# Start-up reordering of the encoder layer: x transposes between the modulation matmuls, the u-projection weights loaded in halves, the rotary tables built later

A Trainium2 kernel in raw Bass, reviewed for correctness before it was run.

## The reference

~~~python
import jax, jax.numpy as jnp
from jax import lax
import numpy as np
D_MODEL = 1024
BATCH = 1
SEQ = 1024
DEPTH = 1
DEC_BATCH = 1
DEC_SEQ = 256
PAST_LEN = 128
D_MIX = D_MODEL
HEAD_DIM = 64
D_ATTN = D_MIX // 2
N_HEADS = D_ATTN // HEAD_DIM
N_KV_HEADS = 2
Q_PER_KV = N_HEADS // N_KV_HEADS
D_KV = N_KV_HEADS * HEAD_DIM
D_CONV = D_MIX - D_ATTN
CONV_WIDTH = 31
CONV_PAD = CONV_WIDTH // 2
D_IN = D_ATTN + 2 * D_KV + 2 * D_CONV
N_EXPERTS = 16
CAPACITY_FACTOR = 2
D_EXPERT = D_MODEL
GRID_W = 64
ROPE_THETA = 10000.0
ROPE_AXIS_DIM = HEAD_DIM // 2
Q_BLOCK = 128
EPS = 1e-6
kernel_name = "hybrid_conformer_axialgqa_ec_moe_encoder"
def rms_norm(x, g):
    xf = x.astype(jnp.float32)
    y = xf * lax.rsqrt(jnp.mean(xf * xf, axis=-1, keepdims=True) + EPS)
    return (y * g.astype(jnp.float32)).astype(x.dtype)
def layer_norm(x, g, b):
    xf = x.astype(jnp.float32)
    mu = jnp.mean(xf, axis=-1, keepdims=True)
    xc = xf - mu
    y = xc * lax.rsqrt(jnp.mean(xc * xc, axis=-1, keepdims=True) + EPS)
    return (y * g.astype(jnp.float32) + b.astype(jnp.float32)).astype(x.dtype)
def axial_rope_tables(s):
    n_rows = s // GRID_W
    rr, cc = jnp.meshgrid(jnp.arange(n_rows), jnp.arange(GRID_W), indexing='ij')
    row = rr.reshape(-1).astype(jnp.float32)
    col = cc.reshape(-1).astype(jnp.float32)
    inv = ROPE_THETA ** (-jnp.arange(0, ROPE_AXIS_DIM, 2, dtype=jnp.float32) / ROPE_AXIS_DIM)
    ang = jnp.concatenate([row[:, None] * inv, col[:, None] * inv], axis=-1)
    return jnp.cos(ang), jnp.sin(ang)
def apply_rope(x, cos, sin):
    xf = x.astype(jnp.float32)
    x1, x2 = xf[..., 0::2], xf[..., 1::2]
    c, s_ = cos[None, :, None, :], sin[None, :, None, :]
    out = jnp.stack([x1 * c - x2 * s_, x1 * s_ + x2 * c], axis=-1)
    return out.reshape(x.shape).astype(x.dtype)
def blocked_gqa_attention(q, k, v):
    b, s, _, d = q.shape
    nb = s // Q_BLOCK
    qb = q.reshape(b, nb, Q_BLOCK, N_KV_HEADS, Q_PER_KV, d).transpose(1, 0, 2, 3, 4, 5)
    scale = HEAD_DIM ** -0.5
    def one_block(qblk):
        sc = jnp.einsum('bqkgd,bskd->bkgqs', qblk, k).astype(jnp.float32) * scale
        p = jax.nn.softmax(sc, axis=-1)
        return jnp.einsum('bkgqs,bskd->bqkgd', p.astype(v.dtype), v)
    o = lax.map(one_block, qb)
    return o.transpose(1, 0, 2, 3, 4, 5).reshape(b, s, N_HEADS * d)
def conformer_conv(u, conv_w, conv_b, ln_g, ln_b):
    val, gate = jnp.split(u, 2, axis=-1)
    a = val * jax.nn.sigmoid(gate)
    y = lax.conv_general_dilated(a, conv_w, window_strides=(1,), padding=((CONV_PAD, CONV_PAD),),
                                 dimension_numbers=('NWC', 'WIO', 'NWC'), feature_group_count=D_CONV)
    y = layer_norm(y + conv_b, ln_g, ln_b)
    return jax.nn.silu(y)
def expert_choice_ffn(h, w_router, w_gate, w_up, w_down):
    b, s, d = h.shape
    t = h.reshape(-1, d)
    n = t.shape[0]
    cap = CAPACITY_FACTOR * n // N_EXPERTS
    aff = jax.nn.softmax((t @ w_router).astype(jnp.float32), axis=-1)
    g, idx = lax.top_k(aff.T, cap)
    xe = t[idx]
    hid = jax.nn.silu(jnp.einsum('ecd,edf->ecf', xe, w_gate)) * jnp.einsum('ecd,edf->ecf', xe, w_up)
    ye = jnp.einsum('ecf,efd->ecd', hid, w_down) * g[..., None].astype(t.dtype)
    out = jnp.zeros_like(t).at[idx.reshape(-1)].add(ye.reshape(-1, d))
    return out.reshape(b, s, d)
def encoder_layer(x, c, ada_w, ada_b, norm_mix, w_in, q_norm, k_norm, conv_w, conv_b,
                  conv_ln_g, conv_ln_b, w_out, norm_ffn, w_router, w_gate, w_up, w_down):
    b, s, _ = x.shape
    mod = jax.nn.silu(c) @ ada_w + ada_b
    shift1, scale1, gate1, shift2, scale2, gate2 = [m[:, None, :] for m in jnp.split(mod, 6, axis=-1)]
    h = rms_norm(x, norm_mix) * (1 + scale1) + shift1
    z = h @ w_in
    q, k, v, u = jnp.split(z, [D_ATTN, D_ATTN + D_KV, D_ATTN + 2 * D_KV], axis=-1)
    cos, sin = axial_rope_tables(s)
    q = apply_rope(rms_norm(q.reshape(b, s, N_HEADS, HEAD_DIM), q_norm), cos, sin)
    k = apply_rope(rms_norm(k.reshape(b, s, N_KV_HEADS, HEAD_DIM), k_norm), cos, sin)
    v = v.reshape(b, s, N_KV_HEADS, HEAD_DIM)
    attn_out = blocked_gqa_attention(q, k, v)
    conv_out = conformer_conv(u, conv_w, conv_b, conv_ln_g, conv_ln_b)
    mix = jnp.concatenate([attn_out, conv_out], axis=-1) @ w_out
    x = x + gate1 * mix
    h2 = rms_norm(x, norm_ffn) * (1 + scale2) + shift2
    x = x + gate2 * expert_choice_ffn(h2, w_router, w_gate, w_up, w_down)
    return x
def setup_inputs(seed: int = 0) -> dict:
    key = jax.random.key(seed)
    ks = jax.random.split(key, 24)
    f32 = jnp.float32
    nrm = lambda k, shape, sc: jax.random.normal(k, shape, f32) * sc
    D = D_MODEL
    return {
        "x_prompt": nrm(ks[0], (BATCH, SEQ, D), 1.0),
        "x_sample": nrm(ks[1], (DEC_BATCH, DEC_SEQ, D), 1.0),
        "c_prompt": nrm(ks[2], (BATCH, D), 1.0),
        "c_sample": nrm(ks[3], (DEC_BATCH, D), 1.0),
        "ada_w": nrm(ks[4], (DEPTH, D, 6 * D), 0.5 * D ** -0.5),
        "ada_b": nrm(ks[5], (DEPTH, 6 * D), 0.02),
        "norm_mix": 1.0 + nrm(ks[6], (DEPTH, D), 0.05),
        "w_in": nrm(ks[7], (DEPTH, D, D_IN), D ** -0.5),
        "q_norm": 1.0 + nrm(ks[8], (DEPTH, HEAD_DIM), 0.05),
        "k_norm": 1.0 + nrm(ks[9], (DEPTH, HEAD_DIM), 0.05),
        "conv_w": nrm(ks[10], (DEPTH, CONV_WIDTH, 1, D_CONV), CONV_WIDTH ** -0.5),
        "conv_b": nrm(ks[11], (DEPTH, D_CONV), 0.02),
        "conv_ln_g": 1.0 + nrm(ks[12], (DEPTH, D_CONV), 0.05),
        "conv_ln_b": nrm(ks[13], (DEPTH, D_CONV), 0.02),
        "w_out": nrm(ks[14], (DEPTH, D_MIX, D), D_MIX ** -0.5),
        "norm_ffn": 1.0 + nrm(ks[15], (DEPTH, D), 0.05),
        "w_router": nrm(ks[16], (DEPTH, D, N_EXPERTS), D ** -0.5),
        "w_gate": nrm(ks[17], (DEPTH, N_EXPERTS, D, D_EXPERT), D ** -0.5),
        "w_up": nrm(ks[18], (DEPTH, N_EXPERTS, D, D_EXPERT), D ** -0.5),
        "w_down": nrm(ks[19], (DEPTH, N_EXPERTS, D_EXPERT, D), D_EXPERT ** -0.5),
    }
def reference(x_prompt, x_sample, c_prompt, c_sample, ada_w, ada_b, norm_mix, w_in, q_norm, k_norm,
              conv_w, conv_b, conv_ln_g, conv_ln_b, w_out, norm_ffn, w_router, w_gate, w_up, w_down):
    y_prompt = x_prompt
    y_sample = x_sample
    for l in range(DEPTH):
        p = (ada_w[l], ada_b[l], norm_mix[l], w_in[l], q_norm[l], k_norm[l], conv_w[l], conv_b[l],
             conv_ln_g[l], conv_ln_b[l], w_out[l], norm_ffn[l], w_router[l], w_gate[l], w_up[l], w_down[l])
        y_prompt = encoder_layer(y_prompt, c_prompt, *p)
        y_sample = encoder_layer(y_sample, c_sample, *p)
    return (y_prompt, y_sample)
_drawn_inputs = setup_inputs
def setup_inputs(seed=0):
    import zlib
    import numpy as np
    out = dict(_drawn_inputs(seed))
    spreads = {}
    factors = {'ada_b': 3.94,
     'norm_mix': 6.786,
     'q_norm': 8.0,
     'k_norm': 8.0,
     'conv_b': 8.0,
     'conv_ln_g': 7.046,
     'conv_ln_b': 8.0,
     'norm_ffn': 5.212}
    for name, (base, spread) in spreads.items():
        noise = np.random.default_rng([zlib.crc32(name.encode()), seed]).standard_normal(out[name].shape)
        drawn = base * np.exp(spread * noise) if base else spread * noise
        out[name] = __import__('jax').numpy.asarray(drawn.astype(out[name].dtype))
    for name, factor in factors.items():
        out[name] = (out[name] * factor).astype(out[name].dtype)
    return out
~~~

## The kernel before

This version passed the check below.

Parts that the change does not touch are left out, as marked.

~~~python
from contextlib import ExitStack
import numpy as np
import concourse.bass as bass
from concourse import mybir
F32 = mybir.dt.float32
F32R = mybir.dt.float32r
U32 = mybir.dt.uint32
ACT = mybir.ActivationFunctionType
ALU = mybir.AluOpType
AX = mybir.AxisListType
P = 128
D = 1024
KC = D // P
SP_TOK, SS_TOK = 1024, 256
TOK = SP_TOK + SS_TOK
NT = TOK // P
NPAIR = NT // 2
HD = 64
NH = 8
NKV = 2
QPK = NH // NKV
DA = NH * HD
DKV = NKV * HD
DC = D - DA
CC = DC // P
TAPS = 31
PAD = TAPS // 2
D_IN = DA + 2 * DKV + 2 * DC
NQKV = DA + 2 * DKV
NE = 16
CAP_P = 2 * SP_TOK // NE
CAP_S = 2 * SS_TOK // NE
CAP = CAP_P + CAP_S
EPS = 1e-6
LOWEST = -1.0
A_PROMPT = PAD
A_SAMPLE = PAD + SP_TOK + 2 * PAD
A_LEN = A_SAMPLE + SS_TOK + PAD
A_ROW = A_LEN + 4
C_SAMPLE = SP_TOK + 2 * PAD
SPANS = ((0, SP_TOK // 2), (SP_TOK // 2, SP_TOK // 2), (C_SAMPLE, SS_TOK))
SPAN = SP_TOK // 2
PROMPT_TILES = SP_TOK // P
STEP_TAPS = 2
assert STEP_TAPS * 2 * PROMPT_TILES >= TAPS
SHIFT1, SCALE1, GATE1, SHIFT2, SCALE2, GATE2 = (i * KC for i in range(6))
ADA_BLOCK = 512
STRIP = 32
ADA_SETS = ((SHIFT1, 4), (GATE1, 4), (SCALE2, 4))
ROW_C, ROW_NMIX, ROW_NFFN, ROW_CB, ROW_LG, ROW_LB, ROW_AB = 0, 16, 24, 32, 36, 40, 44
ROWS = ROW_AB + 48
def encoder_layer(nc, x_p, x_s, c_p, c_s, ada_w, ada_b, norm_mix, w_in, q_norm, k_norm, conv_w, conv_b,
                  ln_g, ln_b, w_out, norm_ffn, w_router, w_gate, w_up, w_down, rope_cos, rope_sin,
                  y_p, y_s):
    xn_p = nc.dram_tensor("xn_prompt", (SP_TOK, D), F32).ap()
    xn_s = nc.dram_tensor("xn_sample", (SS_TOK, D), F32).ap()
# ... lines 57 to 59 left out
    Z2 = Z1 + 81920
    Z3 = Z2 + 93184
    at = {"small": small}
    def put(name, shape, dt, offset):
        return nc.alloc_sbuf_tensor_at(name, shape, dt, offset=offset)
    def keep(name, shape, dt=F32):
        n = int(np.prod(shape[1:])) * 4
        t = put(name, shape, dt, at["small"])
        at["small"] += (n + 31) // 32 * 32
        assert at["small"] <= Z1
        return t
    ident = keep("ident", [P, P])
    ones = keep("ones", [P, P])
# ... lines 73 to 93 left out
    strip_no = keep("strip_no", [P, 1])
    smx = keep("smx", [P, 3, NT])
    mod_rows = keep("mod_rows", [P, ADA_BLOCK])
    rope_c = put("rope_c", [P, 8, 2, HD], F32, at["small"])
    rope_s = put("rope_s", [P, 8, 2, HD], F32, at["small"] + 4096)
    gate1_row = put("gate1_row", [P, 2, D], F32, at["small"])
    assert at["small"] + 8192 <= Z1, at["small"] + 8192 - Z1
    x_in = put("x_in", [P, 2, D], F32, Z1)
    h_t = put("h_t", [P, 2, KC, 2 * P], F32, Z1 + 8192)
    w_in_sb = put("w_in_sb", [P, KC, D_IN], F32, Z1 + 24576)
    ada = [put(f"ada{k}", [P, 4 * ADA_BLOCK], F32, Z2 + 8192 * k if k < KC - 1 else Z1 + 8192) for k in range(KC)]
    rows = put("rows", [ROWS, P], F32, Z3)
    taps_row = put("taps_row", [TAPS, DC], F32, Z3 + 512)
    gains = put("gains", [P, 2, HD], F32, Z3 + 2560)
    ngains = put("ngains", [P, 2, HD], F32, Z3 + 3072)
    cos_sb = put("cos_sb", [P, 8, HD // 2], F32, Z1 + 16384)
    sin_sb = put("sin_sb", [P, 8, HD // 2], F32, Z1 + 17408)
    q_st = put("q_st", [P, NT, NH, P], F32R, Z2)
    k_hi = put("k_hi", [P, NKV, TOK], F32R, Z2 + 40960)
    k_lo = put("k_lo", [P, NKV, TOK], F32R, Z2 + 51200)
    v_one = put("v_one", [P, NT, NKV, HD + 1], F32, Z2 + 61440)
    a_t = put("a_t", [P, CC, A_ROW], F32, Z2 + 71680)
    junk = put("junk", [P, D], F32, Z3 + 4096)
    qk = [put(f"qk{i}", [P, 10, HD], F32, Z3 + 8192 + 2560 * i) for i in range(2)]
    sq = put("sq", [P, 10, HD], F32, Z3 + 13312)
    rot1 = sq
    rot2 = put("rot2", [P, 10, HD], F32, Z3 + 15872)
    sig = put("sig", [P, 2, 2 * P], F32, Z3 + 18432)
    ada2_at = [Z1, Z1 + 8192] + [Z1 + 32768 + 8192 * i for i in range(KC - 2)]
    ada2 = [put(f"ada2_{k}", [P, 4 * ADA_BLOCK], F32, ada2_at[k]) for k in range(KC)]
    diag = [put(f"diag{i}", [P, 2, 4, P], F32, o) for i, o in enumerate((Z1 + 28672, Z3 + 16384))]
    c_t = [put(f"c_t{i}", [P, CC, n], F32, Z3 + 8192 * i) for i, (_, n) in enumerate(SPANS)]
    w_out_sb = put("w_out_sb", [P, KC, D], F32, Z1)
    probs = put("probs", [P, 2, SP_TOK], F32, Z1 + 32768)
# ... lines 128 to 142 left out
    mix_lo = put("mix_lo", [P, CC, TOK], F32R, Z1 + 57344)
    c_lo = [put(f"c_lo{i}", [P, CC, n], F32R, Z3 + 8192 * i) for i, (_, n) in enumerate(SPANS)]
    logits_t = put("logits_t", [NE, TOK], F32, Z2 + 81920)
    HALF = SP_TOK // 2
    HT = HALF // P
    LOW2 = 32
    RANKED = LOW2 + NE
    aff_h = put("aff_h", [P, HT, 3, NE], F32, Z2 + 87040)
    aff_r = put("aff_r", [P, SS_TOK // P, NE], F32, Z2 + 87808)
    aff_p = put("aff_p", [RANKED, HALF], F32, Z1 + 77824)
    flip = put("flip", [P, P], F32, Z3 + 20480)
    top_sb = put("top_sb", [P, 2, RANKED], F32, Z2 + 91648)
    from_low = put("from_low", [P, NE], F32, Z2 + 92032)
# ... lines 156 to 162 left out
    NPH = 3
    STREAM = NPH * KC
    RING = STREAM // 2
# ... lines 166 to 169 left out
    assert len(high) == RING
    xg_p = put("xg_p", [CAP_P, D], F32, Z3)
    xg_s = put("xg_s", [CAP_S, D], F32, Z3 + 4096)
    x_hi = put("x_hi", [P, KC, P], F32R, Z3 + 8192)
    x_full = put("x_full", [P, KC, P], F32, Z3 + 12288)
    x_lo = put("x_lo", [P, KC, P], F32R, Z3 + 12288)
    gate2_p = put("gate2_p", [P, D], F32, Z3 + 16384)
    hid = put("hid", [CAP_P, D], F32, Z2 + 65536)
    hid_hi = put("hid_hi", [P, KC, P], F32R, Z2 + 69632)
# ... lines 179 to 182 left out
    hs_t = put("hs_t", [P, KC, CAP_S], F32, Z2 + 82944)
    hid_s = put("hid_s", [2 * CAP_S, 2, D // 4], F32, Z2 + 83968)
    ye_s = put("ye_s", [P, D // 4], F32, Z2 + 86016)
    sil_s = put("sil_s", [P, 2, D // 4], F32, Z2 + 88064)
    gate2_s = put("gate2_s", [P, D // 4], F32, at["small"])
    with ExitStack() as ctx:
        two = [ctx.enter_context(nc.psum_tensor(f"banks{2 * i}", [P, 2, 512], F32)) for i in range(4)]
        def bank(k):
            return two[k // 2][:, k % 2, :]
        def sem(name):
            return ctx.enter_context(nc.semaphore(name))
        rows_loaded = sem("rows_loaded")
        gains_loaded = sem("gains_loaded")
        router_loaded = sem("router_loaded")
        ada_loaded = [sem(f"ada_loaded{k}") for k in range(KC // 2)]
        wu_loaded = sem("wu_loaded")
        wqkv_loaded = sem("wqkv_loaded")
        w_out_loaded = sem("w_out_loaded")
        x_loaded = sem("x_loaded")
        ident_made = sem("ident_made")
        fills_made = sem("fills_made")
        pad_made = sem("pad_made")
        cols_turned = sem("cols_turned")
        cols_ready = sem("cols_ready")
        silu_ready = sem("silu_ready")
        ada_used = sem("ada_used")
        rows_ready = sem("rows_ready")
        rows_copied = sem("rows_copied")
        rows_turned = sem("rows_turned")
        mod_ready = sem("mod_ready")
        scale_ready = sem("scale_ready")
        gains_scaled = sem("gains_scaled")
        tables_ready = sem("tables_ready")
        x_squared = sem("x_squared")
        x_root = sem("x_root")
# ... lines 218 to 343 left out
        def group(p):
            return 1 if p == NPAIR - 1 else 0
        def x_rows(p):
            src = x_s[0] if group(p) else x_p[0, 2 * P * p:2 * P * (p + 1), :]
            return src.rearrange("(a q) d -> q a d", q=P)
        def a_cols(p):
            return A_SAMPLE if group(p) else A_PROMPT + 2 * P * p
        def attention_phases():
            n = 0
# ... lines 353 to 357 left out
        STEPS = sum(ph[2] for ph in phases)
        HEADS_ALL = STEPS * QPK
# ... lines 360 to 365 left out
        def last_tile(i, l, first):
            j, t0, _, s0 = phases[i]
            if first:
                pj, pt0, pnt, _ = phases[i - 1]
                return s0 - 1, pt0 + pnt - 1, pj
            return l + (s0 - 1), l + (t0 - 1), j
        MEAN_BANK = (0, 1, 3)
        VAR_BANK = (1, 1, 3)
        def tile_parts(t_mix, t_c, q):
            o = P * (q % (SPAN // P))
            return t_mix[:, :, P * q:P * (q + 1)], t_c[q // (SPAN // P)][:, :, o:o + P]
        block = ctx.enter_context(nc.Block())
        @block.sync
        def _(sp):
            for r, src, n in ((ROW_C, c_p[0], KC), (ROW_C + KC, c_s[0], KC), (ROW_NMIX, norm_mix[0], KC),
                              (ROW_NFFN, norm_ffn[0], KC), (ROW_CB, conv_b[0], CC), (ROW_LG, ln_g[0], CC),
                              (ROW_LB, ln_b[0], CC), (ROW_AB, ada_b[0], 6 * KC)):
                sp.dma_start(rows[r:r + n, :], src.rearrange("(k q) -> k q", q=P)).then_inc(rows_loaded, 16)
            sp.dma_start(taps_row[:, :], conv_w[0, :, 0, :]).then_inc(rows_loaded, 16)
            ada_view = ada_w[0].rearrange("(k q) n -> k q n", q=P)
            def ada_cols(s):
                c, n = ADA_SETS[s]
                return slice(P * c, P * c + ADA_BLOCK * n)
            for k in range(KC):
                sp.dma_start(ada[k][:, :], ada_view[k, :, ada_cols(0)]).then_inc(ada_loaded[k // 2], 16)
                if k == 3:
                    sp.dma_start(x_in[:, :, :], x_rows(0)).then_inc(x_loaded, 16)
                    sp.dma_start(gains[:, 0, :], q_norm[0].partition_broadcast(P)).then_inc(gains_loaded, 16)
                    sp.dma_start(gains[:, 1, :], k_norm[0].partition_broadcast(P)).then_inc(gains_loaded, 16)
                    sp.dma_start(cos_sb[:, :, :], rope_cos.rearrange("(t q) i -> q t i", q=P)).then_inc(gains_loaded, 16)
                    sp.dma_start(sin_sb[:, :, :], rope_sin.rearrange("(t q) i -> q t i", q=P)).then_inc(gains_loaded, 16)
            w_view = w_in[0].rearrange("(k q) n -> q k n", q=P)
            sp.dma_start(w_in_sb[:, :, NQKV:], w_view[:, :, NQKV:]).then_inc(wu_loaded, 16)
            sp.dma_start(w_in_sb[:, :, 0:NQKV], w_view[:, :, 0:NQKV]).then_inc(wqkv_loaded, 16)
            sp.dma_start(router[:, :, :], w_router[0].rearrange("(k q) e -> q k e", q=P)).then_inc(router_loaded, 16)
            for p in range(1, NPAIR):
                n = turn_at["x", p - 1] + 3
                sp.wait_ge(t_ready[n % 2], n // 2 + 1)
                sp.dma_start(x_in[:, :, :], x_rows(p)).then_inc(x_loaded, 16)
            n = turn_at["x", NPAIR - 1] + 3
            sp.wait_ge(t_ready[n % 2], n // 2 + 1)
            sp.wait_ge(qkv_ready, 2 * NT - 4)
            for k in range(KC):
                if k == 2:
                    sp.wait_ge(qkv_ready, 2 * NT)
                sp.dma_start(ada2[k][:, :], ada_view[k, :, ada_cols(1)]).then_inc(ada_loaded[k // 2], 16)
            for k in range(KC):
                if k < KC - 1:
                    sp.wait_ge(ada_used, (KC - 1) + k + 1)
                else:
# ... lines 416 to 422 left out
            down_view = w_down[0].rearrange("e (k q) n -> e q k n", q=P)
            def load_gate_up(e, h, before=None):
                for i in range(KC // 2):
                    if before is not None:
                        sp.wait_ge(chunk_used, before + KC * h + 2 * i + 2)
                    pair = slice(2 * i, 2 * i + 2)
                    sp.dma_start(raw[h][:, pair, 0:D // 2], gate_view[e, h, :, pair, :]).then_inc(raw_loaded[2 * h + i // 2], 16)
                    sp.dma_start(raw[h][:, pair, D // 2:D], up_view[e, h, :, pair, :]).then_inc(raw_loaded[2 * h + i // 2], 16)
            def load_down(e, before=None):
                for i in range(KC // 2):
                    if before is not None:
                        sp.wait_ge(chunk_used, before + 2 * KC + 2 * i + 2)
                    pair = slice(2 * i, 2 * i + 2)
# ... lines 436 to 462 left out
        def _(pool):
# ... lines 464 to 502 left out
            def copy_q(n, h, t, head):
                if n is not None:
                    pool.wait_ge(scores_ready, n - 1)
                pool.tensor_copy(q_now[:, h % 2, :], q_st[:, t, head, :]).then_inc(q_copied, 1)
            j0, t0, _, _ = phases[0]
            copy_q(None, 0, t0, j0 * QPK)
            copy_q(None, 1, t0, j0 * QPK + 1)
            for i, (j, t0, nt, s0) in enumerate(phases):
                follow = (phases[i + 1][0], phases[i + 1][1]) if i + 1 < len(phases) else None
                def ahead(l, first, last):
                    n = (l + s0) * QPK
                    copy_q(n + 2, 2, l + t0, j * QPK + 2)
                    copy_q(n + 3, 3, l + t0, j * QPK + 3)
                    nxt = follow if last else (j, l + (t0 + 1))
                    if nxt is not None:
                        nj, tile = nxt
                        copy_q(n + 4, 0, tile, nj * QPK)
# ... lines 520 to 531 left out
            for i in range(2 * KC):
                pool.tensor_scalar(diag2[:, i, :], ident[:, :], mod[:, GATE2 + i % KC, i // KC:i // KC + 1], None,
                                   ALU.mult).then_inc(diag2_made, 1)
            def fetch(e, n):
# ... lines 536 to 538 left out
                pool.sem_inc(pool_steps, 1)
                pool.indirect_dma_start(xg_s[:, :], None, xn_s, bass.IndirectOffsetOnAxis(i_now[0:CAP_S, 1:2], axis=0)).then_inc(gathered_s, 16)
                pool.indirect_dma_start(xg_p[:, :], None, xn_p, bass.IndirectOffsetOnAxis(i_now[:, 0:1], axis=0)).then_inc(gathered_p, 16)
            pool.wait_ge(top_ready, 5)
            pool.wait_ge(fills_made, 6)
# ... lines 544 to 549 left out
            def expert(e, more):
# ... lines 551 to 558 left out
                pool.sem_inc(pool_steps, 1)
                pool.indirect_dma_start(y_s_strips, bass.IndirectOffsetOnAxis(i_now[:, 3:4], axis=0), ye_s[:, :], None,
                                        compute_op=ALU.add).then_inc(scattered, 16)
                pool.wait_ge(y_p_ready, e + 2)
                pool.sem_inc(pool_steps, 1)
                pool.indirect_dma_start(y_p[0], bass.IndirectOffsetOnAxis(i_now[:, 2:3], axis=0), ye_p[:, :], None,
                                        compute_op=ALU.add).then_inc(scattered, 16)
                pool.wait_ge(scattered, 32 * e + 32)
                pool.sem_inc(ye_free, 1)
            with pool.Fori(0, NE - 1) as e:
                expert(e, True)
            expert(NE - 1, False)
        @block.scalar
        def _(act):
            act.wait_ge(cols_ready, 1)
            act.wait_ge(pad_made, 1)
            act.activation(silu_pad[:, :, 0:2], cols[:, ROW_C:ROW_C + 2 * KC].rearrange("p (g k) -> p k g", g=2),
                           ACT.Silu).then_inc(silu_ready, 1)
            def copy_rows(s):
                r = STRIP * ADA_SETS[s][1]
                act.wait_ge(rows_ready, s + 1)
                if s:
                    act.wait_ge(rows_turned, s)
                act.activation(mod_rows[0:r, :], bank(2)[0:r, :], ACT.Copy).then_inc(rows_copied, 1)
            copy_rows(0)
            def square_x(p):
                act.wait_ge(x_loaded, 16 * (p + 1))
                if p:
                    act.wait_ge(x_recip, p)
                for a in range(2):
                    if p or a:
                        act.wait_ge(x_squared, 2 * p + a)
                    act.activation(junk[:, :], x_in[:, a, :], ACT.Square, accum_out=ss_x[:, a:a + 1]).then_inc(x_squared, 1)
                act.wait_ge(x_squared, 2 * p + 2)
                act.activation(rt_x[:, :], ss_x[:, :], ACT.Sqrt, scale=1.0 / D, bias=eps_col[:, :]).then_inc(x_root, 1)
            def x_out(p, i):
                n = turn_at["x", p] + i
                act.wait_ge(t_ready[n % 2], n // 2 + 1)
                for c in range(2):
                    k = 2 * i + c
# ... lines 599 to 620 left out
                act.activation(qk[a][:, 0:NH, :], bank(4 + a).rearrange("p (h d) -> p h d", h=NH), ACT.Copy).then_inc(qkv_copied, 1)
                act.wait_ge(qkv_ready, 2 * q + 2)
                act.activation(qk[a][:, NH:NH + NKV, :], bank(6 + a)[:, 0:DKV].rearrange("p (h d) -> p h d", h=NKV), ACT.Copy)
                act.activation(v_one[:, q, :, 0:HD], bank(6 + a)[:, DKV:2 * DKV].rearrange("p (h d) -> p h d", h=NKV),
                               ACT.Copy).then_inc(qkv_copied, 1)
                act.wait_ge(sq_summed, q + 1)
                act.activation(rt_q[:, a, :], ss_q[:, a, :], ACT.Sqrt, scale=1.0 / HD, bias=eps_col[:, :]).then_inc(q_root, 1)
            def sigmoid(p, i):
                n = CC * p + i
                act.wait_ge(u_ready, n + 1)
                if n >= 2:
                    act.wait_ge(u_gated, n - 1)
                act.activation(sig[:, n % 2, :], bank(2 + n % 2)[:, 256:512], ACT.Sigmoid).then_inc(sig_ready, 1)
            act.wait_ge(fills_made, 6)
            square_x(0)
            act.wait_ge(scale_ready, 1)
            x_out(0, 0)
            x_out(0, 2)
            for p in range(NPAIR):
                if p + 1 < NPAIR:
                    square_x(p + 1)
                sigmoid(p, 0)
                if p:
                    high_out(p - 1, 0, 0)
                    high_out(p - 1, 0, 1)
                sigmoid(p, 1)
                if p:
                    high_out(p - 1, 0, 2)
                    high_out(p - 1, 1, 0)
                    high_out(p - 1, 1, 1)
                sigmoid(p, 2)
# ... lines 652 to 667 left out
            def root(s):
                n = SPANS[s][1]
                act.wait_ge(var_ready, s + 1)
                act.activation(rt_c[s][:, :], bank(VAR_BANK[s])[:, 0:n], ACT.Sqrt, scale=1.0 / DC, bias=eps_col[:, :]).then_inc(root_ready, 1)
            def silu_span(s):
                for c in range(CC):
# ... lines 674 to 676 left out
            def gate_row_out(n):
                act.wait_ge(gate_rows_ready, n + 1)
                act.activation(gate1_row[:, n // 2, 512 * (n % 2):512 * (n % 2) + 512], bank(4 + n % 2), ACT.Copy).then_inc(gate_rows_copied, 1)
            copy_rows(1)
            for n in range(4):
                gate_row_out(n)
            copy_rows(2)
            squares(0)
            root(0)
# ... lines 686 to 715 left out
            for i, (j, t0, nt, s0) in enumerate(phases):
                def soft(l, first, last):
                    n = (l + s0) * QPK
                    nxt_nk = nt if not last else phases[i + 1][2] if i + 1 < len(phases) else None
                    for h in range(QPK):
                        if h + 1 < QPK:
# ... lines 722 to 870 left out
        def _(pe):
# ... lines 872 to 877 left out
            last.then_inc(cols_turned, 1)
            def mod_step(s, k, w, loaded):
                if s == 0 and k == 0:
                    pe.wait_ge(silu_ready, 1)
                if s and k == 0:
                    pe.wait_ge(rows_copied, s)
                pe.wait_ge(ada_loaded[k // 2], 32 * loaded)
                for j in range(ADA_SETS[s][1]):
                    last = pe.matmul(bank(2)[STRIP * j:STRIP * (j + 1), :], silu_pad[:, k, :], w[:, ADA_BLOCK * j:ADA_BLOCK * (j + 1)],
                                     start=(k == 0), stop=(k == KC - 1))
                last.then_inc(rows_ready if k == KC - 1 else ada_used, 1)
            def mod_turn(s, out):
                r = STRIP * ADA_SETS[s][1]
                pe.wait_ge(rows_copied, s + 1)
                for i in range(4):
                    last = pe.transpose(bank(out)[:, P * i:P * i + r], mod_rows[0:r, P * i:P * (i + 1)], ident[0:r, 0:r])
                last.then_inc(rows_turned, 1)
            for k in range(KC):
                mod_step(0, k, ada[k], 1)
            mod_turn(0, 7)
            def turn_x(p, i):
                n = turn_at["x", p] + i
                pe.wait_ge(x_normed, 2 * p + 2)
                if n >= 2:
                    pe.wait_ge(t_free[n % 2], n // 2)
                for c in range(2):
                    for a in range(2):
                        last = pe.transpose(bank(n % 2)[:, 256 * c + P * a:256 * c + P * (a + 1)],
                                            x_in[:, a, P * (2 * i + c):P * (2 * i + c + 1)], ident[:, :])
                last.then_inc(t_ready[n % 2], 1)
            def turn_q(p, a, i):
                n = turn_at["q", p, a] + i
                pe.wait_ge(rotated, 2 * p + a + 1)
                pe.wait_ge(t_free[n % 2], n // 2)
                for h in range(4 if i < 2 else NKV):
                    last = pe.transpose(bank(n % 2)[0:HD, P * h:P * (h + 1)], qk[a][:, 4 * i + h, :], ident[:, :])
                last.then_inc(t_ready[n % 2], 1)
            def project_u(p, i, part):
                if i == 0 and part == 0:
                    for b in range(2):
                        n = turn_at["x", p] + 2 + b
                        pe.wait_ge(t_free[n % 2], n // 2 + 1)
                n = CC * p + i
                if n >= 2:
                    pe.wait_ge(u_gated, n - 1)
                col = NQKV + DC * part + P * i
                for k in range(KC):
                    last = pe.matmul(bank(2 + n % 2)[:, 256 * part:256 * part + 256], w_in_sb[:, k, col:col + P],
                                     h_t[:, (p + 1) % 2, k, :], start=(k == 0), stop=(k == KC - 1))
                if part == 1:
                    last.then_inc(u_ready, 1)
            def project_qkv(p, a):
                q = 2 * p + a
                if q >= 2:
                    pe.wait_ge(qkv_copied, 2 * q - 2)
                for b, c0, n in ((4 + a, 0, DA), (6 + a, DA, 2 * DKV)):
                    for k in range(KC):
                        last = pe.matmul(bank(b)[:, 0:n], h_t[:, (p + 1) % 2, k, P * a:P * (a + 1)], w_in_sb[:, k, c0:c0 + n],
                                         start=(k == 0), stop=(k == KC - 1))
                    last.then_inc(qkv_ready, 1)
            for i in range(4):
                turn_x(0, i)
            pe.wait_ge(wu_loaded, 16)
            pe.wait_ge(rows_copied, 1)
            for p in range(NPAIR):
                project_u(p, 0, 0)
                project_u(p, 0, 1)
                project_u(p, 1, 0)
                if p:
                    turn_q(p - 1, 0, 0)
                    turn_q(p - 1, 0, 1)
                project_u(p, 1, 1)
                if p:
                    turn_q(p - 1, 0, 2)
                project_u(p, 2, 0)
                if p:
                    turn_q(p - 1, 1, 0)
                    turn_q(p - 1, 1, 1)
                project_u(p, 2, 1)
                if p:
                    turn_q(p - 1, 1, 2)
                project_u(p, 3, 0)
                if p + 1 < NPAIR:
                    turn_x(p + 1, 0)
                    turn_x(p + 1, 1)
                project_u(p, 3, 1)
                if p + 1 < NPAIR:
                    turn_x(p + 1, 2)
                    turn_x(p + 1, 3)
                if p == 0:
                    pe.wait_ge(wqkv_loaded, 16)
# ... lines 969 to 994 left out
            for k in range(KC):
                mod_step(1, k, ada2[k], 2)
            mod_turn(1, 7)
            for n in range(4):
                gate_row(n)
            for k in range(KC):
                mod_step(2, k, ada2[k], 3)
            pe.wait_ge(mod_ready, 2)
            mod_turn(2, 7)
            for n in (last_turn - 1, last_turn):
                pe.wait_ge(t_free[n % 2], n // 2 + 1)
# ... lines 1006 to 1010 left out
            def scores(n, h, j, t0, nk, first=False):
# ... lines 1012 to 1015 left out
                for c in range(0, P * nk, 512):
                    w = min(512, P * nk - c)
                    for part, ks in enumerate((k_hi, k_lo)):
                        last = pe.matmul(two[h % 2][:, c // 512, 0:w], q_now[:, h % 2, :], ks[:, j, k0 + c:k0 + c + w],
                                         start=(part == 0), stop=(part == 1))
                last.then_inc(scores_ready, 1)
            def turn_probs(n, h, nk):
# ... lines 1023 to 1272 left out
            pe.wait_ge(top_ready, 5)
            pe.wait_ge(gate2_ready, 2)
            pe.sem_inc(chunk_used, RING)
            turn_xs(0)
            turn_x_rows(0)
            pe.wait_ge(xs_scaled, 1)
            strips(0, 0)
            with pe.Fori(0, NE - 1) as e:
                expert(e, True)
            expert(NE - 1, False)
        @block.vector
        def _(dve):
            dve.wait_ge(cols_turned, 1)
            dve.tensor_copy(cols[:, :], bank(0)[:, 0:ROWS]).then_inc(cols_ready, 1)
            dve.tensor_copy(taps[:, :, :], bank(0)[:, 128:128 + CC * TAPS].rearrange("p (c t) -> p c t", c=CC)).then_inc(cols_ready, 1)
            dve.wait_ge(gains_loaded, 64)
            dve.tensor_scalar(gains[:, 0, :], gains[:, 0, :], HD ** -0.5, None, ALU.mult).then_inc(gains_scaled, 1)
            dve.wait_ge(gains_scaled, 1)
            dve.tensor_scalar(ngains[:, :, :], gains[:, :, :], -1.0, None, ALU.mult).then_inc(gains_scaled, 1)
            dve.wait_ge(gains_scaled, 2)
            for g in range(2):
                gain = gains[:, g, :].rearrange("p (i b) -> p i b", b=2)
                ngain = ngains[:, g, :].rearrange("p (i b) -> p i b", b=2)
                out_c = rope_c[:, :, g, :].rearrange("p t (i b) -> p t i b", b=2)
                out_s = rope_s[:, :, g, :].rearrange("p t (i b) -> p t i b", b=2)
                def over_tiles(v):
                    return v.unsqueeze(1).to_broadcast([P, 8, HD // 2])
                for b in range(2):
                    dve.tensor_tensor(out_c[:, :, :, b], cos_sb[:, :, :], over_tiles(gain[:, :, b]), ALU.mult).then_inc(tables_ready, 1)
                dve.tensor_tensor(out_s[:, :, :, 0], sin_sb[:, :, :], over_tiles(ngain[:, :, 1]), ALU.mult).then_inc(tables_ready, 1)
                dve.tensor_tensor(out_s[:, :, :, 1], sin_sb[:, :, :], over_tiles(gain[:, :, 0]), ALU.mult).then_inc(tables_ready, 1)
            def norm_x(p):
                dve.wait_ge(x_root, p + 1)
                dve.reciprocal(rs_x[:, :], rt_x[:, :]).then_inc(x_recip, 1)
                dve.wait_ge(x_recip, p + 1)
                for a in range(2):
                    dve.tensor_scalar(x_in[:, a, :], x_in[:, a, :], rs_x[:, a:a + 1], None, ALU.mult).then_inc(x_normed, 1)
            norm_x(0)
            dve.wait_ge(rows_turned, 1)
            dve.wait_ge(cols_ready, 2)
            def mod_cols(s, turned=7):
                c0, nb = ADA_SETS[s]
                for j in range(nb):
                    c = c0 + 4 * j
                    bias = cols[:, ROW_AB + c:ROW_AB + c + 4].unsqueeze(2).to_broadcast([P, 4, 2])
                    turn = bank(turned).rearrange("p (i r) -> p i r", i=4)[:, :, STRIP * j:STRIP * j + 2]
                    last = dve.tensor_tensor(mod[:, c:c + 4, :], turn, bias, ALU.add)
# ... lines 1320 to 1322 left out
            def scale_of(out, norm_row, scale_col):
                gain = cols[:, norm_row:norm_row + KC].unsqueeze(2).to_broadcast([P, KC, 2])
                dve.scalar_tensor_tensor(out=out[:, :, :], in0=mod[:, scale_col:scale_col + KC, :], scalar=1.0, in1=gain,
                                         op0=ALU.add, op1=ALU.mult).then_inc(scale_ready, 1)
            scale_of(a1, ROW_NMIX, SCALE1)
# ... lines 1328 to 1351 left out
            def qk_norm(q):
# ... lines 1353 to 1357 left out
                dve.wait_ge(q_recip, q + 1)
                dve.tensor_tensor(qk[a][:, :, :], qk[a][:, :, :], rs_q[:, a, :].unsqueeze(2).to_broadcast([P, 10, HD]),
                                  ALU.mult).then_inc(q_normed, 1)
                dve.wait_ge(q_normed, q + 1)
                for g, h0, nh in ((0, 0, NH), (1, NH, NKV)):
                    tab = rope_c[:, q % 8, g:g + 1, :].to_broadcast([P, nh, HD])
                    dve.tensor_tensor(rot1[:, h0:h0 + nh, :], qk[a][:, h0:h0 + nh, :], tab, ALU.mult).then_inc(rot1_ready, 1)
                dve.wait_ge(rot1_ready, 2 * q + 2)
# ... lines 1366 to 1383 left out
                    tap(s, i % CC, i // CC)
            BESIDE = 40
            def beside(p, first, last):
                if p >= NPAIR - 2:
                    o = BESIDE * (p - NPAIR + 2)
                    some_taps(0, o + first, o + last)
            x_out(0, 1)
            x_out(0, 3)
            for p in range(NPAIR):
                if p + 1 < NPAIR:
                    norm_x(p + 1)
                if p == NPAIR - 2:
                    dve.wait_ge(x_squared, NT)
                    dve.wait_ge(fills_made, 6)
                gate_u(p, 0)
                beside(p, 0, 4)
                if p:
                    low_out(p - 1, 0, 0)
                    low_out(p - 1, 0, 1)
                beside(p, 4, 6)
                gate_u(p, 1)
                if p:
                    low_out(p - 1, 0, 2)
                beside(p, 6, 10)
                if p:
                    low_out(p - 1, 1, 0)
                    low_out(p - 1, 1, 1)
                beside(p, 10, 12)
                gate_u(p, 2)
                if p:
                    low_out(p - 1, 1, 2)
# ... lines 1415 to 1428 left out
            def centre(s):
                dve.wait_ge(mean_ready, s + 1)
                for c in range(CC):
                    dve.scalar_tensor_tensor(out=c_t[s][:, c, :], in0=bank(MEAN_BANK[s])[:, 0:SPANS[s][1]], scalar=-1.0 / DC,
                                             in1=c_t[s][:, c, :], op0=ALU.mult, op1=ALU.add).then_inc(centred, 1)
            def scale_span(s):
# ... lines 1435 to 1448 left out
            def gate_diag(n):
                for i in range(4):
                    k = GATE1 + 4 * (n % 2) + i
                    dve.tensor_scalar(diag[n // 2][:, n % 2, i, :], ident[:, :], mod[:, k, n // 2:n // 2 + 1], None, ALU.mult).then_inc(diag_ready, 1)
            some_taps(0, 2 * BESIDE, 100)
            dve.wait_ge(rows_turned, 2)
# ... lines 1455 to 1478 left out
            def divide(step):
# ... lines 1480 to 1482 left out
                dve.wait_ge(sums_inverted, step + 1)
                dve.tensor_tensor(out_rows[:, :, :], o[:, :, 0:HD], rsum[:, :, :].to_broadcast([P, QPK, HD]), ALU.mult).then_inc(out_divided, 1)
            maximum(0, 0, phases[0][2])
            maximum(1, 1, phases[0][2])
# ... lines 1487 to 1545 left out
            def norm_x1(q):
# ... lines 1547 to 1549 left out
                dve.wait_ge(x1_recip, q + 1)
                dve.tensor_scalar(xn2[:, a, :], x1[:, a, :], rs_x[:, 0:1], None, ALU.mult).then_inc(xn2_ready, 1)
            def h2_out(p):
                g = group(p)
# ... lines 1554 to 1582 left out
            def shift_logits(g, lg, v, m):
                dve.wait_ge(logits_turned, g + 1)
                dve.tensor_reduce(m, lg, AX.X, ALU.max).then_inc(router_max, 1)
                dve.wait_ge(router_max, g + 1)
                dve.tensor_tensor(v, lg, m.unsqueeze(len(m.shape)).to_broadcast(list(v.shape)), ALU.subtract).then_inc(router_shifted, 1)
            def affinities(g, v, m, inv):
                dve.wait_ge(router_exp, g + 1)
# ... lines 1590 to 1592 left out
                dve.wait_ge(router_inv, g + 1)
                dve.tensor_tensor(v, v, inv.unsqueeze(len(inv.shape)).to_broadcast(list(v.shape)), ALU.mult).then_inc(aff_ready, 1)
            def top_eight(vals, top, idx, r, step):
                if r:
# ... lines 1597 to 1602 left out
            TP = SP_TOK // P
# ... lines 1604 to 1638 left out
            dve.tensor_copy(top_p[:, 1, :], idx_p[:, :]).then_inc(top_float, 2)
            dve.tensor_copy(top_s4[:, 0, :, :], top_s[:, 0:1, :].to_broadcast([NE, 4, CAP_S])).then_inc(top_float, 1)
            dve.tensor_copy(top_s4[:, 1, :, :], idx_s[:, :].unsqueeze(1).to_broadcast([NE, 4, CAP_S])).then_inc(top_float, 1)
            dve.wait_ge(top_turned, 1)
            dve.tensor_copy(top_sb[:, :, :], bank(0)[:, 0:2 * RANKED].rearrange("p (i e) -> p i e", i=2)).then_inc(top_copied, 1)
# ... lines 1644 to 1749 left out
_INS = ["x_prompt", "x_sample", "c_prompt", "c_sample", "ada_w", "ada_b", "norm_mix", "w_in", "q_norm", "k_norm",
        "conv_w", "conv_b", "conv_ln_g", "conv_ln_b", "w_out", "norm_ffn", "w_router", "w_gate", "w_up", "w_down"]
def kernel(**inputs):
# ... lines 1753 to 1759 left out
    for name, a in arrays.items():
        args.append(nc.dram_tensor(name, a.shape, mybir.dt.from_np(a.dtype), kind="ExternalInput").ap())
    for name, shape in (("out_prompt", (1, SP_TOK, D)), ("out_sample", (1, SS_TOK, D))):
        args.append(nc.dram_tensor(name, shape, F32, kind="ExternalOutput").ap())
# ... lines 1764 to 1767 left out
~~~

## The change

The change shortens the prologue. The first two x transposes run on the tensor engine before the last two modulation chunks, and ScalarE squares x before it copies the modulation rows. The u columns of `w_in` arrive in two halves with a semaphore each, so that `project_u` can begin on the first half. The gains and the cos/sin loads go behind the weights, and the rotary tables are built on VectorE after the first gated block, with `cos_sb` and `sin_sb` moved out of the `h_t` area.

~~~diff
--- before.py
+++ after.py
@@ -105,10 +105,10 @@
     rows = put("rows", [ROWS, P], F32, Z3)
     taps_row = put("taps_row", [TAPS, DC], F32, Z3 + 512)
     gains = put("gains", [P, 2, HD], F32, Z3 + 2560)
     ngains = put("ngains", [P, 2, HD], F32, Z3 + 3072)
-    cos_sb = put("cos_sb", [P, 8, HD // 2], F32, Z1 + 16384)
-    sin_sb = put("sin_sb", [P, 8, HD // 2], F32, Z1 + 17408)
+    cos_sb = put("cos_sb", [P, 8, HD // 2], F32, Z3 + 15872)
+    sin_sb = put("sin_sb", [P, 8, HD // 2], F32, Z3 + 16896)
     q_st = put("q_st", [P, NT, NH, P], F32R, Z2)
     k_hi = put("k_hi", [P, NKV, TOK], F32R, Z2 + 40960)
     k_lo = put("k_lo", [P, NKV, TOK], F32R, Z2 + 51200)
     v_one = put("v_one", [P, NT, NKV, HD + 1], F32, Z2 + 61440)
@@ -194,9 +194,9 @@
         rows_loaded = sem("rows_loaded")
         gains_loaded = sem("gains_loaded")
         router_loaded = sem("router_loaded")
         ada_loaded = [sem(f"ada_loaded{k}") for k in range(KC // 2)]
-        wu_loaded = sem("wu_loaded")
+        wu_loaded = [sem(f"wu_loaded{h}") for h in range(2)]
         wqkv_loaded = sem("wqkv_loaded")
         w_out_loaded = sem("w_out_loaded")
         x_loaded = sem("x_loaded")
         ident_made = sem("ident_made")
@@ -389,15 +389,18 @@
             for k in range(KC):
                 sp.dma_start(ada[k][:, :], ada_view[k, :, ada_cols(0)]).then_inc(ada_loaded[k // 2], 16)
                 if k == 3:
                     sp.dma_start(x_in[:, :, :], x_rows(0)).then_inc(x_loaded, 16)
-                    sp.dma_start(gains[:, 0, :], q_norm[0].partition_broadcast(P)).then_inc(gains_loaded, 16)
-                    sp.dma_start(gains[:, 1, :], k_norm[0].partition_broadcast(P)).then_inc(gains_loaded, 16)
-                    sp.dma_start(cos_sb[:, :, :], rope_cos.rearrange("(t q) i -> q t i", q=P)).then_inc(gains_loaded, 16)
-                    sp.dma_start(sin_sb[:, :, :], rope_sin.rearrange("(t q) i -> q t i", q=P)).then_inc(gains_loaded, 16)
             w_view = w_in[0].rearrange("(k q) n -> q k n", q=P)
-            sp.dma_start(w_in_sb[:, :, NQKV:], w_view[:, :, NQKV:]).then_inc(wu_loaded, 16)
+            for h in range(2):
+                for part in range(2):
+                    c = NQKV + DC * part + 256 * h
+                    sp.dma_start(w_in_sb[:, :, c:c + 256], w_view[:, :, c:c + 256]).then_inc(wu_loaded[h], 16)
             sp.dma_start(w_in_sb[:, :, 0:NQKV], w_view[:, :, 0:NQKV]).then_inc(wqkv_loaded, 16)
+            sp.dma_start(gains[:, 0, :], q_norm[0].partition_broadcast(P)).then_inc(gains_loaded, 16)
+            sp.dma_start(gains[:, 1, :], k_norm[0].partition_broadcast(P)).then_inc(gains_loaded, 16)
+            sp.dma_start(cos_sb[:, :, :], rope_cos.rearrange("(t q) i -> q t i", q=P)).then_inc(gains_loaded, 16)
+            sp.dma_start(sin_sb[:, :, :], rope_sin.rearrange("(t q) i -> q t i", q=P)).then_inc(gains_loaded, 16)
             sp.dma_start(router[:, :, :], w_router[0].rearrange("(k q) e -> q k e", q=P)).then_inc(router_loaded, 16)
             for p in range(1, NPAIR):
                 n = turn_at["x", p - 1] + 3
                 sp.wait_ge(t_ready[n % 2], n // 2 + 1)
@@ -579,9 +582,8 @@
                 act.wait_ge(rows_ready, s + 1)
                 if s:
                     act.wait_ge(rows_turned, s)
                 act.activation(mod_rows[0:r, :], bank(2)[0:r, :], ACT.Copy).then_inc(rows_copied, 1)
-            copy_rows(0)
             def square_x(p):
                 act.wait_ge(x_loaded, 16 * (p + 1))
                 if p:
                     act.wait_ge(x_recip, p)
@@ -632,8 +634,9 @@
                     act.wait_ge(u_gated, n - 1)
                 act.activation(sig[:, n % 2, :], bank(2 + n % 2)[:, 256:512], ACT.Sigmoid).then_inc(sig_ready, 1)
             act.wait_ge(fills_made, 6)
             square_x(0)
+            copy_rows(0)
             act.wait_ge(scale_ready, 1)
             x_out(0, 0)
             x_out(0, 2)
             for p in range(NPAIR):
@@ -891,11 +894,10 @@
                 pe.wait_ge(rows_copied, s + 1)
                 for i in range(4):
                     last = pe.transpose(bank(out)[:, P * i:P * i + r], mod_rows[0:r, P * i:P * (i + 1)], ident[0:r, 0:r])
                 last.then_inc(rows_turned, 1)
-            for k in range(KC):
+            for k in range(KC - 2):
                 mod_step(0, k, ada[k], 1)
-            mod_turn(0, 7)
             def turn_x(p, i):
                 n = turn_at["x", p] + i
                 pe.wait_ge(x_normed, 2 * p + 2)
                 if n >= 2:
@@ -934,11 +936,16 @@
                     for k in range(KC):
                         last = pe.matmul(bank(b)[:, 0:n], h_t[:, (p + 1) % 2, k, P * a:P * (a + 1)], w_in_sb[:, k, c0:c0 + n],
                                          start=(k == 0), stop=(k == KC - 1))
                     last.then_inc(qkv_ready, 1)
-            for i in range(4):
-                turn_x(0, i)
-            pe.wait_ge(wu_loaded, 16)
+            turn_x(0, 0)
+            turn_x(0, 1)
+            for k in range(KC - 2, KC):
+                mod_step(0, k, ada[k], 1)
+            mod_turn(0, 7)
+            turn_x(0, 2)
+            turn_x(0, 3)
+            pe.wait_ge(wu_loaded[0], 32)
             pe.wait_ge(rows_copied, 1)
             for p in range(NPAIR):
                 project_u(p, 0, 0)
                 project_u(p, 0, 1)
@@ -946,8 +953,10 @@
                 if p:
                     turn_q(p - 1, 0, 0)
                     turn_q(p - 1, 0, 1)
                 project_u(p, 1, 1)
+                if p == 0:
+                    pe.wait_ge(wu_loaded[1], 32)
                 if p:
                     turn_q(p - 1, 0, 2)
                 project_u(p, 2, 0)
                 if p:
@@ -1284,24 +1293,25 @@
         def _(dve):
             dve.wait_ge(cols_turned, 1)
             dve.tensor_copy(cols[:, :], bank(0)[:, 0:ROWS]).then_inc(cols_ready, 1)
             dve.tensor_copy(taps[:, :, :], bank(0)[:, 128:128 + CC * TAPS].rearrange("p (c t) -> p c t", c=CC)).then_inc(cols_ready, 1)
-            dve.wait_ge(gains_loaded, 64)
-            dve.tensor_scalar(gains[:, 0, :], gains[:, 0, :], HD ** -0.5, None, ALU.mult).then_inc(gains_scaled, 1)
-            dve.wait_ge(gains_scaled, 1)
-            dve.tensor_scalar(ngains[:, :, :], gains[:, :, :], -1.0, None, ALU.mult).then_inc(gains_scaled, 1)
-            dve.wait_ge(gains_scaled, 2)
-            for g in range(2):
-                gain = gains[:, g, :].rearrange("p (i b) -> p i b", b=2)
-                ngain = ngains[:, g, :].rearrange("p (i b) -> p i b", b=2)
-                out_c = rope_c[:, :, g, :].rearrange("p t (i b) -> p t i b", b=2)
-                out_s = rope_s[:, :, g, :].rearrange("p t (i b) -> p t i b", b=2)
-                def over_tiles(v):
-                    return v.unsqueeze(1).to_broadcast([P, 8, HD // 2])
-                for b in range(2):
-                    dve.tensor_tensor(out_c[:, :, :, b], cos_sb[:, :, :], over_tiles(gain[:, :, b]), ALU.mult).then_inc(tables_ready, 1)
-                dve.tensor_tensor(out_s[:, :, :, 0], sin_sb[:, :, :], over_tiles(ngain[:, :, 1]), ALU.mult).then_inc(tables_ready, 1)
-                dve.tensor_tensor(out_s[:, :, :, 1], sin_sb[:, :, :], over_tiles(gain[:, :, 0]), ALU.mult).then_inc(tables_ready, 1)
+            def make_tables():
+                dve.wait_ge(gains_loaded, 64)
+                dve.tensor_scalar(gains[:, 0, :], gains[:, 0, :], HD ** -0.5, None, ALU.mult).then_inc(gains_scaled, 1)
+                dve.wait_ge(gains_scaled, 1)
+                dve.tensor_scalar(ngains[:, :, :], gains[:, :, :], -1.0, None, ALU.mult).then_inc(gains_scaled, 1)
+                dve.wait_ge(gains_scaled, 2)
+                for g in range(2):
+                    gain = gains[:, g, :].rearrange("p (i b) -> p i b", b=2)
+                    ngain = ngains[:, g, :].rearrange("p (i b) -> p i b", b=2)
+                    out_c = rope_c[:, :, g, :].rearrange("p t (i b) -> p t i b", b=2)
+                    out_s = rope_s[:, :, g, :].rearrange("p t (i b) -> p t i b", b=2)
+                    def over_tiles(v):
+                        return v.unsqueeze(1).to_broadcast([P, 8, HD // 2])
+                    for b in range(2):
+                        dve.tensor_tensor(out_c[:, :, :, b], cos_sb[:, :, :], over_tiles(gain[:, :, b]), ALU.mult).then_inc(tables_ready, 1)
+                    dve.tensor_tensor(out_s[:, :, :, 0], sin_sb[:, :, :], over_tiles(ngain[:, :, 1]), ALU.mult).then_inc(tables_ready, 1)
+                    dve.tensor_tensor(out_s[:, :, :, 1], sin_sb[:, :, :], over_tiles(gain[:, :, 0]), ALU.mult).then_inc(tables_ready, 1)
             def norm_x(p):
                 dve.wait_ge(x_root, p + 1)
                 dve.reciprocal(rs_x[:, :], rt_x[:, :]).then_inc(x_recip, 1)
                 dve.wait_ge(x_recip, p + 1)
@@ -1395,8 +1405,10 @@
                 if p == NPAIR - 2:
                     dve.wait_ge(x_squared, NT)
                     dve.wait_ge(fills_made, 6)
                 gate_u(p, 0)
+                if p == 0:
+                    make_tables()
                 beside(p, 0, 4)
                 if p:
                     low_out(p - 1, 0, 0)
                     low_out(p - 1, 0, 1)
~~~

## The check

The check is the build for the chip, then a run in the instruction-level simulator with its race detector on. The run must end, and the outputs must be finite and agree with the reference within bounds. The ways it can end:

A. it passes
B. a data race: two accesses to the same memory (SBUF, PSUM or DRAM) that nothing orders, a PSUM bank conflict among them
C. a semaphore race: a wait that different increments can meet, or an increment or clear that is not ordered with a wait and can change what the wait sees
D. deadlock or hang: instructions wait on each other for ever, whether the build finds the cycle, the simulator stops, or the run times out
E. NaN or inf turns up in an output or on the way
F. wrong values: finite, but they differ from the reference by more than the check allows
G. a read of memory that was never written or still holds another tile's data, or an access out of bounds
H. the build refuses the kernel: no space, an operand or instruction that the hardware rules do not allow, or a check of the builder such as low-precision accumulation
I. the chip stops the program with an error

## The review, before the run

**New home of cos/sin.** Each table is 8·32·4 = 1024 bytes, so they take Z3+15872..17920.
- `sq`/`rot1` ends at exactly 15872 and `sig` starts at 18432, so both are clear.
- `rot2` (15872..18432) overlaps, as do `diag[1]` and `c_t[1]`/`c_t[2]`. `rot2` serves the rotation in `qk_norm`. `make_tables()` runs after `gate_u(0, 0)`, before any `qk_norm` can have its data. `qk_norm` also waits on `q_recip` and `q_normed`, which later VectorE instructions raise, so the table reads are finished by then.
- `diag` and the later `c_t` spans come after the loop. The DMA writes are ordered by `dve.wait_ge(gains_loaded, 64)`, from four loads of 16.
- The old place was `h_t[:, 1]`, written by `x_out(0, ·)`. With tables now built after `x_out(0)`, the move is required, and it was made.
- `gains`/`ngains` (Z3+2560..3584) lie under `c_t[0]`, whose taps start at p = 3, long after `make_tables`.

**Cycle check over the prologue.**
- ScalarE: silu, `fills_made`, `square_x(0)`, `copy_rows(0)`, `scale_ready`.
- TensorE: modulation k = 0..5, `turn_x(0,0)`, `turn_x(0,1)`, k = 6 and 7, `mod_turn`, `turn_x(0,2)`, `turn_x(0,3)`.
- VectorE: column copies, `norm_x(0)`, then `rows_turned`.

`turn_x(0,0)` needs `x_normed` 2, which needs `x_root` 1. ScalarE now gives that before it waits for `rows_ready` 1. Leaving `copy_rows(0)` first would have deadlocked. `turn_x(0,2)` needs `t_free[0]` ≥ 1 from `x_out(0,0)`, which needs `scale_ready`, hence `mod_turn(0, 7)`; that stands earlier in TensorE order. No cycle.

**PSUM.**
- The bank 2 groups stay open across two transposes into banks 0 and 1. Per the Trainium skill (PSUM — Partial Sum Buffer), a starting matmul clears written-bits only in its own bank and quadrants, so the partial sums survive.
- Bank 0 still holds cols and taps for VectorE. `turn_x(0,0)` waits for `x_normed`, raised after both copies in VectorE order.
- `project_u(0,0,0)` overwrites bank 2 only after `pe.wait_ge(rows_copied, 1)`.
- Bank 7 is read by `mod_cols` before the `x_out` that lets `project_u` start, and `project_qkv` follows that.

**ada[7]** sits in `h_t[:, 0]`, first written by `x_out(1, ·)`. That needs `t_ready` from `turn_x(1, ·)`, issued long after `mod_step(0, 7)`.

**Split weights.** Half 0 loads columns 768..1024 and 1280..1536, which are i = 0, 1 for both parts. Half 1 loads 1024..1280 and 1536..1792, for i = 2, 3. Each semaphore gets 2·16 = 32, and only the full 32 is awaited. `wu_loaded[1]` is awaited before `project_u(0, 2, 0)`. The old qkv load was also in flight, interleaved by k, while the u columns were read, so strided overlap is not a new case for the detector.

**SP queue.** The moved loads have no waits before them, and they precede the `x_rows(1)` wait. The VectorE wait inside p = 0 therefore always completes.

**Unseen lines.** The place that deserves the least trust is what the omitted code waits for.
- A `tables_ready` wait on VectorE ahead of `gate_u(0, 0)` would hang. The natural place is `qk_norm` or a consumer of the tables, and no such wait is visible in the start-up sequence.
- A fill counted in `fills_made` 6 that waits for the modulation to finish would also hang, because ScalarE now needs the fills before k = 6 can run. The layout argues against it. `v_one` (from Z2+61440) and `a_t` lie beyond `ada[6]`, which ends at Z2+57344, and `ada[7]` was put in Z1, clear of `v_one`.

Numerics are unchanged: the same operations on the same data. One more semaphore is used, which is unlikely to exceed the supply.

Chances: A 0.82, B 0.05, C 0.01, D 0.07, E 0.01, F 0.01, G 0.01, H 0.01, I 0.01.

Forecast: A

## The result

The version passed the check. It also gave the right result on a Trainium2 chip.

## An earlier try

An earlier version of this change deadlocked:

~~~text
DeadlockException: Deadlock detected!
simulate(): machine quiescent with 49 timeline(s) still parked — deadlock:
  core 0 I-2146: parked on DeviceAcquire { device: Engine { engine: PE, component: WAIT_STAGE }, role: OTHER, parts: DeviceParts { mask: 65535, mode: 0 } }
  core 0 I-2146: parked on SemWait { wait: SyncWait { sync_type: semaphore, id: 129, ant_name: Some("x_normed"), wait_mode: sem_ge_imm, wait_value: Some(2), wait_reg: None }, receive_overhead_ns: 29 }
  core 0 I-2147: parked on DeviceAcquire { device: Engine { engine: PE, component: WAIT_STAGE }, role: OTHER, parts: DeviceParts { mask: 65535, mode: 0 } }
  core 0 I-2148: parked on DeviceAcquire { device: Engine { engine: PE, component: WAIT_STAGE }, role: OTHER, parts: DeviceParts { mask: 65535, mode: 0 } }
  core 0 I-2149: parked on DeviceAcquire { device: Engine { engine: PE, component: WAIT_STAGE }, role: OTHER, parts: DeviceParts { mask: 65535, mode: 0 } }
  core 0 I-2151: parked on DeviceAcquire { device: Engine { engine: PE, component: WAIT_STAGE }, role: OTHER, parts: DeviceParts { mask: 65535, mode: 0 } }
[cut]
~~~

From that version to this one:

~~~diff
--- before.py
+++ after.py
@@ -100,20 +100,20 @@
     assert at["small"] + 8192 <= Z1, at["small"] + 8192 - Z1
     x_in = put("x_in", [P, 2, D], F32, Z1)
     h_t = put("h_t", [P, 2, KC, 2 * P], F32, Z1 + 8192)
     w_in_sb = put("w_in_sb", [P, KC, D_IN], F32, Z1 + 24576)
     ada = [put(f"ada{k}", [P, 4 * ADA_BLOCK], F32, Z2 + 8192 * k if k < KC - 1 else Z1 + 8192) for k in range(KC)]
     rows = put("rows", [ROWS, P], F32, Z3)
     taps_row = put("taps_row", [TAPS, DC], F32, Z3 + 512)
     gains = put("gains", [P, 2, HD], F32, Z3 + 2560)
     ngains = put("ngains", [P, 2, HD], F32, Z3 + 3072)
-    cos_sb = put("cos_sb", [P, 8, HD // 2], F32, Z1 + 16384)
-    sin_sb = put("sin_sb", [P, 8, HD // 2], F32, Z1 + 17408)
+    cos_sb = put("cos_sb", [P, 8, HD // 2], F32, Z3 + 15872)
+    sin_sb = put("sin_sb", [P, 8, HD // 2], F32, Z3 + 16896)
     q_st = put("q_st", [P, NT, NH, P], F32R, Z2)
     k_hi = put("k_hi", [P, NKV, TOK], F32R, Z2 + 40960)
     k_lo = put("k_lo", [P, NKV, TOK], F32R, Z2 + 51200)
     v_one = put("v_one", [P, NT, NKV, HD + 1], F32, Z2 + 61440)
     a_t = put("a_t", [P, CC, A_ROW], F32, Z2 + 71680)
     junk = put("junk", [P, D], F32, Z3 + 4096)
     qk = [put(f"qk{i}", [P, 10, HD], F32, Z3 + 8192 + 2560 * i) for i in range(2)]
     sq = put("sq", [P, 10, HD], F32, Z3 + 13312)
     rot1 = sq
@@ -577,19 +577,18 @@
             act.wait_ge(pad_made, 1)
             act.activation(silu_pad[:, :, 0:2], cols[:, ROW_C:ROW_C + 2 * KC].rearrange("p (g k) -> p k g", g=2),
                            ACT.Silu).then_inc(silu_ready, 1)
             def copy_rows(s):
                 r = STRIP * ADA_SETS[s][1]
                 act.wait_ge(rows_ready, s + 1)
                 if s:
                     act.wait_ge(rows_turned, s)
                 act.activation(mod_rows[0:r, :], bank(2)[0:r, :], ACT.Copy).then_inc(rows_copied, 1)
-            copy_rows(0)
             def square_x(p):
                 act.wait_ge(x_loaded, 16 * (p + 1))
                 if p:
                     act.wait_ge(x_recip, p)
                 for a in range(2):
                     if p or a:
                         act.wait_ge(x_squared, 2 * p + a)
                     act.activation(junk[:, :], x_in[:, a, :], ACT.Square, accum_out=ss_x[:, a:a + 1]).then_inc(x_squared, 1)
                 act.wait_ge(x_squared, 2 * p + 2)
@@ -630,18 +629,19 @@
                 act.activation(rt_q[:, a, :], ss_q[:, a, :], ACT.Sqrt, scale=1.0 / HD, bias=eps_col[:, :]).then_inc(q_root, 1)
             def sigmoid(p, i):
                 n = CC * p + i
                 act.wait_ge(u_ready, n + 1)
                 if n >= 2:
                     act.wait_ge(u_gated, n - 1)
                 act.activation(sig[:, n % 2, :], bank(2 + n % 2)[:, 256:512], ACT.Sigmoid).then_inc(sig_ready, 1)
             act.wait_ge(fills_made, 6)
             square_x(0)
+            copy_rows(0)
             act.wait_ge(scale_ready, 1)
             x_out(0, 0)
             x_out(0, 2)
             for p in range(NPAIR):
                 if p + 1 < NPAIR:
                     square_x(p + 1)
                 sigmoid(p, 0)
                 if p:
                     high_out(p - 1, 0, 0)
~~~

## Which parts matter

Each of these was run through the same check:

- the change without its part at lines 1288 to 1399 (from `dve.wait_ge(gains_loaded, 64)`) of the kernel before: passed the check

## Why

**ScalarE order against TensorE order.** This is the riskiest place, and the earlier try decides it.

- On TensorE, `turn_x(0, 0)` stands before `mod_step(0, k, ada[k], 1)` for k = 6 and 7. Its wait is `pe.wait_ge(x_normed, 2 * p + 2)`, which is 2 for p = 0.
- In the earlier try, ScalarE had `copy_rows(0)` before `square_x(0)`.
- In code order: TensorE held `rows_ready` behind `turn_x(0, 0)`, because only k = 7 increments it. ScalarE held `x_root` behind `act.wait_ge(rows_ready, s + 1)`. VectorE's `norm_x(0)` stood behind `x_root`.
- So TensorE waited for VectorE, VectorE for ScalarE, and ScalarE for TensorE. The tool shows the TensorE end: an instruction parked on `x_normed` with `wait_value: Some(2)`.

In this version `square_x(0)` comes first. Apart from `cols_ready` and `pad_made`, which the silu step ahead of it already waits for, and its own `x_squared`, it needs `fills_made` 6 and `x_loaded` 16. None of these comes from modulation chunk 6 or 7; the passing run closes that for the fill lines left out. After that, `x_normed` reaches 2, the two transposes run, k = 7 raises `rows_ready`, and `copy_rows(0)` lets `mod_turn(0, 7)` proceed.

The diff from the earlier try also moved the cos/sin tables. The semaphore chain, not the move, explains the parked wait: no semaphore in that chain depends on a buffer address.

**The second pair of transposes.** `turn_x(0, 2)` and `turn_x(0, 3)` need banks 0 and 1 freed by `x_out(0, 0)` on ScalarE and `x_out(0, 1)` on VectorE. Both follow the modulation columns, which need `rows_turned` 1. `mod_turn(0, 7)` stands before both transposes. Putting it after them would close a new cycle; not run.

**Address of the cos/sin tables.** The old place, Z1+16384, is the start of `h_t[:, 1]`. By the index `(p + 1) % 2` that TensorE reads, pair 0's activations are there. With `make_tables()` after `gate_u(0, 0)`, those activations and the tables would share bytes. The new place, Z3+15872 to Z3+17920, lies under `rot2`, which GpSimd first writes behind its wait for `q_normed`, raised in `qk_norm` by a VectorE instruction later than the table reads. Whether the old address fails once the deadlock is cured was not run; the earlier try stopped on the hang.

**Late tables.** The run without the part at lines 1288 to 1399 builds the tables at the start of VectorE's program and passed. So the deferral is not needed for correctness. It also shows that an early `dve.wait_ge(gains_loaded, 64)` does not hang with the four loads behind the weights, as SP has no wait before them. That run does not test the old address.

**Weight halves.** For h = 0 the columns are 768 to 1024 and 1280 to 1536, which are i = 0 and 1 of both parts. For h = 1 they are 1024 to 1280 and 1536 to 1792. Each semaphore gets 2 · 16 = 32, and `pe.wait_ge(wu_loaded[0], 32)` and `pe.wait_ge(wu_loaded[1], 32)` wait for all of it. The second stands before `project_u(p, 2, 0)`. Waiting for 16 could pass with parts of both loads missing; not run.

**PSUM.** The bank 2 group stays open across transposes into banks 0 and 1. The Trainium skill (PSUM — Partial Sum Buffer) says a starting matmul clears written-bits only in its own bank and quadrants. `pe.wait_ge(rows_copied, 1)` still guards bank 2 before `project_u`.

The evidence does not settle whether the prologue became faster, nor whether each of the other edits is needed on its own.

## On a chip

The version also gave the right result on a Trainium2 chip, so nothing known is left open for correctness in that run. It does not show that every engine and DMA timing has been met, nor any gain in speed; for the half-weight loads the code waits for the full 32, which fits the Trainium skill (DMA: Bandwidth & Descriptors), where a partial count does not say which bytes landed.

## The review in hindsight

The forecast was right. The deciding step was the cycle check that listed all three engines' programs and concluded: "Leaving `copy_rows(0)` first would have deadlocked." The earlier try had that order and hung with TensorE parked on `x_normed` 2, the wait that the review named.

"With tables now built after `x_out(0)`, the move is required" follows from the layout, but no run shows it. The run with the tables left at the start keeps them ahead of `x_out(0, ·)`, so it does not speak to that claim.

The two doubts about unseen lines, a `tables_ready` wait and a slow fill, were fair to leave open and are closed by the pass.

One small gap: the cycle check gives the `t_free[0]` need of `turn_x(0,2)` but not the `t_free[1]` need of `turn_x(0,3)`, which comes from VectorE's `x_out(0, 1)`. It holds for the same reason, `mod_turn(0, 7)` standing first.

## What to carry to other kernels

When work is moved ahead on one in-order engine, write out the waits of every engine that feeds it and move their producers ahead too. Here the first two x transposes went before the last two modulation chunks, and this needed ScalarE's `square_x(0)` to go before `copy_rows(0)` as well; the earlier try, without that, hung. When one load is split over several DMAs, match each half's columns with the consumer's indices and wait for the sum of all increments. When a read is moved later, check what else is written at its address in between.
